# A change to a kernel

A Trainium2 kernel in raw Bass. Each change is traced through the code before it is run; then its result is given, and at the end why.

## The inputs

From the reference program:

~~~python
D_MODEL = 1024
BATCH = 1
SEQ = 256
DEPTH = 2
GRID_W = 64
CTX_LEN = 256
N_MOD = 6
NORM_EPS = 1e-6
NEG_INF = -1e30
ROPE_BASE = 10000.0
Q_BLOCK = 128
A_HEAD_DIM = 64
A_HEADS = D_MODEL // (2 * A_HEAD_DIM)
A_WIDTH = A_HEADS * A_HEAD_DIM
WIN_ROWS_MAX = 8
WIN_COLS = 16
B_WIDTH = D_MODEL // 2
B_CONV = 31
C_WIDTH = D_MODEL // 2
C_CONV = 3
D_QK_DIM = 64
D_V_DIM = 2 * D_QK_DIM
D_HEADS = D_MODEL // (4 * D_QK_DIM)
D_QK_COLS = D_HEADS * 2 * D_QK_DIM
D_WIDTH = D_HEADS * D_V_DIM
EVEN_IN = 3 * A_WIDTH + 2 * B_WIDTH
EVEN_OUT = A_WIDTH + B_WIDTH
ODD_IN = 3 * C_WIDTH + 2 * D_QK_COLS + D_WIDTH
ODD_OUT = C_WIDTH + D_WIDTH
N_GROUPS = 4
EXPERTS_PER_GROUP = 8
N_EXPERTS = N_GROUPS * EXPERTS_PER_GROUP
TOP_K = 2
D_EXPERT = D_MODEL // 4
N_EVEN = (DEPTH + 1) // 2
N_ODD = DEPTH // 2
kernel_name = "hybrid_natten_conformer_shortconv_diffattn_hmoe_dit"
_drawn_inputs = setup_inputs
def setup_inputs(seed: int = 0) -> dict:
    key = jax.random.key(seed)
    ks = iter(jax.random.split(key, 32))
    def nrm(shape, scale):
        return jax.random.normal(next(ks), shape, jnp.float32) * scale
    return {
        "x": nrm((BATCH, SEQ, D_MODEL), 1.0),
        "c": nrm((BATCH, D_MODEL), 1.0),
        "ctx": nrm((BATCH, CTX_LEN, D_MODEL), 1.0),
        "c_ctx": nrm((D_MODEL,), 1.0),
        "w_mod": nrm((DEPTH, D_MODEL, N_MOD * D_MODEL), D_MODEL ** -0.5),
        "b_mod": nrm((DEPTH, N_MOD * D_MODEL), 0.02),
        "norm_mix": 1.0 + nrm((DEPTH, D_MODEL), 0.05),
        "norm_ffn": 1.0 + nrm((DEPTH, D_MODEL), 0.05),
        "norm_final": 1.0 + nrm((D_MODEL,), 0.05),
        "even_w_in": nrm((N_EVEN, D_MODEL, EVEN_IN), D_MODEL ** -0.5),
        "even_w_out": nrm((N_EVEN, EVEN_OUT, D_MODEL), EVEN_OUT ** -0.5),
        "even_rpb": nrm((N_EVEN, A_HEADS, 2 * WIN_ROWS_MAX - 1, 2 * WIN_COLS - 1), 0.02),
        "even_dw": nrm((N_EVEN, B_CONV, B_WIDTH), B_CONV ** -0.5),
        "even_dw_b": nrm((N_EVEN, B_WIDTH), 0.01),
        "even_ln_g": 1.0 + nrm((N_EVEN, B_WIDTH), 0.05),
        "even_ln_b": nrm((N_EVEN, B_WIDTH), 0.01),
        "odd_w_in": nrm((N_ODD, D_MODEL, ODD_IN), D_MODEL ** -0.5),
        "odd_w_out": nrm((N_ODD, ODD_OUT, D_MODEL), ODD_OUT ** -0.5),
        "odd_conv": nrm((N_ODD, C_CONV, C_WIDTH), C_CONV ** -0.5),
        "odd_lambda": nrm((N_ODD, 4, D_QK_DIM), 0.1),
        "odd_subln": 1.0 + nrm((N_ODD, D_V_DIM), 0.05),
        "moe_wg": nrm((DEPTH, D_MODEL, N_GROUPS), D_MODEL ** -0.5),
        "moe_bg": nrm((DEPTH, N_GROUPS), 0.01),
        "moe_we": nrm((DEPTH, D_MODEL, N_EXPERTS), D_MODEL ** -0.5),
        "moe_be": nrm((DEPTH, N_EXPERTS), 0.01),
        "moe_w1": nrm((DEPTH, N_EXPERTS, D_MODEL, D_EXPERT), D_MODEL ** -0.5),
        "moe_w3": nrm((DEPTH, N_EXPERTS, D_MODEL, D_EXPERT), D_MODEL ** -0.5),
        "moe_w2": nrm((DEPTH, N_EXPERTS, D_EXPERT, D_MODEL), D_EXPERT ** -0.5),
    }
def setup_inputs(seed=0):
    import zlib
    import numpy as np
    out = dict(_drawn_inputs(seed))
    spreads = {}
    factors = {'even_rpb': 3.094, 'odd_subln': 2.754}
    for name, (base, spread) in spreads.items():
        noise = np.random.default_rng([zlib.crc32(name.encode()), seed]).standard_normal(out[name].shape)
        drawn = base * np.exp(spread * noise) if base else spread * noise
        out[name] = jnp.asarray(drawn.astype(out[name].dtype))
    for name, factor in factors.items():
        out[name] = (out[name] * factor).astype(out[name].dtype)
    return out
~~~

## The kernel

This version passes the check below. Parts that the changes do not touch are left out, as marked.

~~~python
from contextlib import ExitStack
import numpy as np
import concourse.bass as bass
from concourse import mybir
F32 = mybir.dt.float32
I32 = mybir.dt.int32
F16 = mybir.dt.float16
ALU = mybir.AluOpType
ACT = mybir.ActivationFunctionType
AX = mybir.AxisListType
P = 128
D = 1024
# ... lines 13 to 28 left out
EXPERTS = GROUPS * PER_GROUP
BLK = 256
RING = 12
SLOT = NCH * BLK
PER_LOOP = 4
CAP = 64
NBLK = TOK // CAP
# ... lines 36 to 38 left out
C_ID, C_SWAP, C_TRI, C_ONE, C_REV, C_IOTA, C_VAL, C_POW, C_OFF = 0, 128, 256, 384, 512, 640, 704, 720, 752
C_END = 756
LATENT, CONTEXT = 0, 1
def constants():
# ... lines 43 to 62 left out
    axis, half, f = (i % 64) // 32, (i % 32) // 16, i % 16
    ang = (place[axis] * inv[f][:, None]).astype(np.float32)
# ... lines 65 to 78 left out
def psum_plan():
    jobs = []
    def add(name, who, wide=1):
# ... lines 82 to 109 left out
    for v in (1, 0):
        add(("mod", 0, v), "dve")
# ... lines 112 to 118 left out
    for what, b, _ in EVEN_BLOCKS[2:]:
# ... lines 120 to 124 left out
    for n in range(UNITS):
# ... lines 126 to 132 left out
        if n in MOD_AFTER:
            add(("mod",) + MOD_AFTER[n], "dve")
# ... lines 135 to 138 left out
    add(("mod", 1, 2), "dve")
# ... lines 140 to 146 left out
    add(("mod", 1, 4), "act")
# ... lines 148 to 150 left out
    add(("mod", 1, 3), "dve")
# ... lines 152 to 189 left out
    add(("mod", 1, 5), "act")
# ... lines 191 to 193 left out
    plan, drained, last_of_bank, at = {}, {"act": 0, "dve": 0}, {}, 0
    for n, (name, who, wide) in enumerate(jobs):
# ... lines 196 to 198 left out
        plan[name] = dict(n=n, bank=banks[0], wide=wide, full=n + 1, who=who, drained=drained[who],
                          before=[last_of_bank[b] for b in banks if b in last_of_bank])
# ... lines 201 to 203 left out
    return plan
def slots_before():
    at, n = {}, 0
    blocks = [(("in0", i), 1) for i in range(len(EVEN_BLOCKS))]
    for name, slots in (("mod01", 4), blocks[0], ("mod00", 4), *blocks[1:], ("mod", 4 * len(MOD_ORDER)), ("mod12", 4),
# ... lines 209 to 218 left out
def ring_place(base, i, q, k):
    if isinstance(i, int) and i == 0 and (q, k) in FIRST:
# ... lines 221 to 223 left out
    final = isinstance(i, int) and (i, q) == (LAST_GROUP, PER_LOOP - 1)
# ... lines 225 to 227 left out
def trunk(nc, A):
    plan = psum_plan()
    at = slots_before()
    ctx = ExitStack()
    with ctx:
# ... lines 233 to 238 left out
        RH = sb("RH", [P, 4096])
# ... lines 240 to 242 left out
        modrow = sb("modrow", [P, MOD_PER_LAYER, BLK])
        grow = sb("grow", [P, 2, BLK])
        const = sb("const", [P, C_END])
# ... lines 246 to 256 left out
        idx = sb("idx", [P, NBLK, 2, EXPERTS], I32)
        sidx = sb("sidx_all", [P, 24], I32)
        extra_i = sb("extra_i", [1, 2, EXPERTS // PER_LOOP], I32)
        ps = ctx.enter_context(nc.psum_tensor("ps", [P, BANKS, 512], F32))
        ident = const[:, C_ID:C_ID + P]
        swap = const[:, C_SWAP:C_SWAP + P]
        reverse = const[:, C_REV:C_REV + P]
        ones = const[:, C_ONE:C_ONE + P]
        iota = const[:, C_IOTA:C_IOTA + CAP]
# ... lines 266 to 296 left out
        XG = RH[:, 0:2048].rearrange("p (b d) -> p b d", b=4)
# ... lines 298 to 308 left out
        GIDXX, SIDXX = sidx[:, 12:13], sidx[:, 14:15]
# ... lines 310 to 352 left out
        dve_drained = sem("dve_drained")
# ... lines 354 to 358 left out
        ld_const, ld_x, ld_ctx, ld_c, ld_bmod, ld_rows, ld_grow, ld_router, ld_lam, ld_rot, ld_final = (
            sem(n) for n in ("ld_const", "ld_x", "ld_ctx", "ld_c", "ld_bmod", "ld_rows", "ld_grow", "ld_router",
                             "ld_lam", "ld_rot", "ld_final"))
# ... lines 362 to 391 left out
        gidx_ready, sidx_ready = sem("gidx_ready"), sem("sidx_ready")
        gathered = [sem(f"gathered{i}") for i in range(4)]
        scattered = [sem(f"scattered{i}") for i in range(2)]
        xT_full, xT_ready = sem("xT_full"), sem("xT_ready")
# ... lines 396 to 418 left out
        tokens = [P * tiles_of[l] for l in (0, 1)]
        hrow = [nc.dram_tensor(f"hrow{l}", [2 * tokens[l], 512], F32).ap() for l in (0, 1)]
        gate_row = {(l, v): nc.dram_tensor(f"gate_row{l}{v}", [2, D], F32).ap() for l in (0, 1) for v in (2, 5)}
        pair_out = [nc.dram_tensor(f"pair_out{l}", [4 * tokens[l], 512], F32).ap() for l in (0, 1)]
# ... lines 423 to 431 left out
        def bank_of(name):
            bank, wide = plan[name]["bank"], plan[name]["wide"]
            return ps[:, bank, :] if wide == 1 else ps[:, bank:bank + wide, :]
        def full(eng, *name):
            eng.wait_ge(psum_full, plan[name]["full"])
            return bank_of(name)
        def drained(eng, *name):
            job = plan[name]
            eng.wait_ge(act_drained if job["who"] == "act" else dve_drained, job["drained"])
        def job_after(i, q, k):
            return (i, q + k) if q + k < PER_LOOP else (i + 1, q + k - PER_LOOP)
        def extra_counts(eng, l, i):
            word = eng.value_load(extra_i[0:1, l, i:i + 1] if isinstance(i, int) else
                                  extra_i[0:1, l, bass.ds(i, 1)], min_val=0, max_val=4095)
# ... lines 446 to 451 left out
        def bias_row(eng, v):
            bias = A["b_mod"][1].rearrange("(v j n) -> v j n", j=4, n=BLK)
            for s in (LATENT, CONTEXT):
                eng.dma_start(modrow[s:P:32, v, :], bias[v]).then_inc(ld_bias1[v], 16)
                if v in (1, 4):
                    name = "norm_mix" if v == 1 else "norm_ffn"
                    eng.dma_start(grow[s:P:32, v // 4, :],
                                  A[name][1].rearrange("(j n) -> j n", n=BLK)).then_inc(ld_bias1[v], 16)
        def store_gate(eng, l, v):
            for s in (LATENT, CONTEXT)[:2 - l]:
                eng.dma_start(gate_row[l, v][s, :].rearrange("(j n) -> j n", n=BLK),
                              modrow[s:P:32, v, :]).then_inc(gate_stored[l, v], 16)
        def position_bias(eng, h):
            rpb = A["even_rpb"]
            rows, cols = rpb.shape[2:]
            for half, row in ((0, 5), (1, 4)):
                src = bass.AP(rpb.tensor, (h * rows + row) * cols + WIN_COLS - GRID_W,
# ... lines 469 to 484 left out
        def _(sp):
            sp.dma_start(const[:, :], A["consts"]).then_inc(ld_const, 16)
# ... lines 487 to 494 left out
            def columns(w, b, rows="features"):
                w = w[:, b * BLK:(b + 1) * BLK]
                def halves(slot):
                    for a in (0, 1):
                        rows_a = w[512 * a:512 * (a + 1), :]
                        yield (slot[:, 1024 * a:1024 * (a + 1)].rearrange("p (j n) -> p j n", n=BLK),
# ... lines 501 to 512 left out
            def experts(l):
                base = at[f"moe{l}"]
                assert slots_filled[0] == base
                def weight(slot, landing, i, q, k):
                    e = i * PER_LOOP + q
                    one = slice(e, e + 1) if isinstance(e, int) else bass.ds(e, 1)
# ... lines 519 to 572 left out
            for i, (_, _, b) in enumerate(EVEN_BLOCKS):
                if i == 5:
                    drained(sp, "col", 0, 0)
                    bias_row(sp, 0)
                    bias_row(sp, 1)
                columns(A["even_w_in"][0], b, rows="tiles")
                if i == 0:
                    modulation(0, (0,))
            for l, v in MOD_ORDER[:3]:
                modulation(l, (v,))
            sp.wait_ge(max_ready, 2)
            for h in (4, 5):
                position_bias(sp, h)
            modulation(0, (5,))
            drained(sp, "mod", 0, 2)
            store_gate(sp, 0, 2)
            sp.wait_ge(max_ready, 6)
            for h in (6, 7):
                position_bias(sp, h)
            modulation(1, (0, 1))
            sp.wait_ge(gate_stored[0, 2], 32)
            bias_row(sp, 2)
            for v in (3, 4):
                drained(sp, "col", 0, v)
                bias_row(sp, v)
            modulation(1, (2,))
            drained(sp, "mod", 0, 5)
            store_gate(sp, 0, 5)
            for b in range(4):
                columns(A["even_w_out"][0], b, rows="tiles")
            sp.wait_ge(gate_stored[0, 5], 32)
            bias_row(sp, 5)
            modulation(1, (4,))
            experts(0)
            modulation(1, (3,))
            for i, (_, _, b) in enumerate(ODD_BLOCKS):
                if i == 2:
                    sp.wait_ge(y_back[0], 16)
                columns(A["odd_w_in"][0], b, rows="tiles")
            for b in range(4):
                columns(A["odd_w_out"][0], b, rows="tiles")
            modulation(1, (5,))
            experts(1)
            sp.wait_ge(stored, 32)
        @block.tensor
        def _(pe):
            order = iter(plan)
            used = [0]
            def open_bank(*name):
                assert next(order) == name, name
                for before in plan[name]["before"]:
                    drained(pe, *before)
                return bank_of(name)
            def close(mm):
                mm.then_inc(psum_full, 1)
            free_due = [0]
            def free(k):
                free_due[0] += k
            def freed(mm):
                if free_due[0]:
                    mm.then_inc(ring_free, free_due[0])
                    free_due[0] = 0
            def slot(n):
                pe.wait_ge(landed[n % RING], 32 * (n // RING + 1))
                return ring[:, n % RING, :].rearrange("p (c n) -> p c n", n=BLK)
            def modulation(l, v, first, give=4):
                bank = open_bank("mod", l, v)
                pe.wait_ge(c_silu, 1)
                for c in range(NCH):
                    if c % 2 == 0:
                        w = slot(first + c // 2).rearrange("p c n -> p (c n)").rearrange("p (r n) -> p r n", r=2)
                    for j in range(4):
                        mm = pe.matmul(bank[32 * j:32 * j + 32, 0:BLK], csilu[:, c, :], w[:, c % 2, BLK * j:BLK * (j + 1)],
                                       start=(c == 0), stop=(c == NCH - 1))
                        if c == 0 and j == 0:
# ... lines 648 to 653 stand in the diff
                    pe.wait_ge(row_scale, 2 * l + (1 if v == 1 else 2))
                else:
                    drained(pe, "mod", l, v)
                pick = ident.rearrange("p (j k) -> p j k", j=4)[:, :, 0:2]
                for hf in (0, 1):
                    mm = pe.matmul(bank[:, 8 * hf:8 * hf + 8].rearrange("p (j s) -> p j s", j=4),
                                   modrow[:, v, P * hf:P * (hf + 1)], pick, start=True, stop=True)
                    freed(mm)
                close(mm)
            def transpose_tile(k, t):
                pe.wait_ge(x_normed, h_before[k] + NORM_ORDER[k].index(t) + 1)
                for a in (0, 1):
                    bank = open_bank("hT", k, t, a)
                    for j in range(4):
                        mm = pe.transpose(bank[:, P * j:P * (j + 1)], H[:, t, 512 * a + P * j:512 * a + P * (j + 1)], ident)
                        freed(mm)
                    close(mm)
            def by_feature(bank, w, ft, moving, modulated=None, stream=None):
                for c in range(NCH):
                    if stream is not None and c % 2 == 0:
                        drained(pe, "xT", stream, c // 2)
                    if modulated is not None:
                        pe.wait_ge(hT_latent, NCH * modulated + c + 1)
                        pe.wait_ge(hT_context, NCH * modulated + c + 1)
                    mm = pe.matmul(bank, w[:, c, P * ft:P * (ft + 1)], moving[:, c, :],
                                   start=(c == 0), stop=(c == NCH - 1))
                    if c == 0:
                        freed(mm)
                return mm
            def by_token(bank, w, tiles, chunk_of):
                for i, t in enumerate(tiles):
                    for c in range(NCH):
                        mm = pe.matmul(bank[:, BLK * i:BLK * (i + 1)], chunk_of(c, t), w[:, c, :],
                                       start=(c == 0), stop=(c == NCH - 1))
                        if c == 0:
                            freed(mm)
                return mm
            def feature_logits(l, t):
                k = 1 + 2 * l
                for a in (0, 1):
                    drained(pe, "hT", k, t, a)
                pe.wait_ge(ld_router, 16 * 6 * (l + 1))
                bank = open_bank("lgT", l, t)
                for c in range(NCH):
                    p = 64 * (c % 2)
                    mm = pe.matmul(bank[p:p + 64, 0:P], WR[:, c, :], hT[:, c, P * t:P * (t + 1)],
                                   start=(c < 2), stop=(c >= NCH - 2))
                    freed(mm)
                close(mm)
            def token_logits(l, t):
                bank = open_bank("lg", l, t)
                drained(pe, "lgT", l, t)
                n = GROUPS + EXPERTS
                for p in (0, 64):
                    mm = pe.matmul(bank[:, 0:n], LT[:, t, :], ident[:, p:p + n], start=(p == 0), stop=(p == 64))
                close(mm)
            def tile_rows(l, t):
                for a in (0, 1):
                    bank = open_bank("h2", l, t, a)
                    for j in range(4):
                        mm = pe.transpose(bank[:, P * j:P * (j + 1)], hT[:, 4 * a + j, P * t:P * (t + 1)], ident)
                        freed(mm)
                    close(mm)
            def out_of(bank, source, chunks, w, t, h):
                for b in (2 * h, 2 * h + 1):
                    for c in chunks:
                        mm = pe.matmul(bank[:, BLK * (b % 2):BLK * (b % 2 + 1)], source[:, c % 4, P * t:P * (t + 1)], w[b][:, c, :],
                                       start=(c == 0 and b % 2 == 0), stop=(c == NCH - 1), skip_group_check=True)
                        freed(mm)
                return mm
            def norm_and_logits(l, early, half):
                k = 1 + 2 * l
                half(0)
                transpose_tile(k, 1)
                for t in early:
# ... lines 729 to 771 left out
            def experts(l):
                n0, base = EXPERTS * l, at[f"moe{l}"]
                def emptied(bank):
                    names = list(plan)[:plan["slots", l, 1]["n"] + 1]
                    drained(pe, *[n for n in names if plan[n]["bank"] <= bank < plan[n]["bank"] + plan[n]["wide"]][-1])
                def T(i, q, start=False):
                    n, b = i * PER_LOOP + (n0 + q), q % 2
                    pe.wait_ge(gathered[q % 4], (i + ((n0 + q) // 4 + 1)) * 16)
                    if not start:
                        pe.wait_ge(xT_ready, n - 1)
                    for j in range(4):
                        mm = pe.transpose(ps[:, b, P * j:P * (j + 1)], XG[:, q % 4, j:512:4], ident)
                        if j == 0:
                            freed(mm)
                    mm.then_inc(xT_full, 1)
                def weight(i, q, k, wait=True):
                    if isinstance(i, int) and i == 0 and (q, k) in SPARE:
# ... lines 789 to 803 left out
                def up(w, xt, bank):
                    for c in range(NCH):
                        for k in (0, 1):
                            mm = pe.matmul(bank[CAP * k:CAP * (k + 1), 0:BLK], xt(c),
                                           w[k][:, BLK * c:BLK * (c + 1)], start=(c == 0), stop=(c == NCH - 1))
                    return mm
                def Hd(i, q):
# ... lines 811 to 813 left out
                    for f in (0, 1):
                        mm = pe.transpose(ps[:, 4, 128 * b + CAP * f:128 * b + CAP * (f + 1)],
                                          HID[:, b, f:BLK:2], ident[0:CAP, 0:CAP])
                        if f == 0:
                            freed(mm)
                    mm.then_inc(hidT_full, 1)
                def Dn(i, q):
                    n, b = i * PER_LOOP + (n0 + q), q % 2
                    pe.wait_ge(hidT_ready, n + 1)
                    w = weight(i, q, 2)
                    down(w, lambda f: HT[:, b, f, :], ps[:, 5 + b, :]).then_inc(y_full, 1)
                def down(w, ht, bank):
                    for f in (0, 1):
                        for k in (0, 1):
                            mm = pe.matmul(bank[CAP * k:CAP * (k + 1), :], ht(f),
                                           w[:, D * f + 512 * k:D * f + 512 * (k + 1)],
                                           start=(f == 0), stop=(f == 1))
                            freed(mm)
                    return mm
                def more(i, q, count):
                    w = [weight(i, q, k, wait=False) for k in (0, 1)]
                    bank = ps[:, 7, :]
                    with pe.If(count > 0):
                        with pe.Fori(0, count):
                            pe.wait_ge(x_y_ready, pe.snap(extras))
                            pe.reg_add(extras, extras, 1)
                            x = pe.snap(extras)
                            pe.wait_ge(x_gathered, x * 16)
                            for j in range(4):
                                mm = pe.transpose(bank[:, P * j:P * (j + 1)], XGX[:, j:512:4], ident)
                            mm.then_inc(x_xT_full, 1)
                            pe.wait_ge(x_xT_ready, x)
                            up(w, lambda c: XTX[:, c % 4, c // 4, :], bank).then_inc(x_up_full, 1)
                            pe.wait_ge(x_hid_ready, x)
                            pe.sem_inc(pe_passed, 1)
                            for f in (0, 1):
                                mm = pe.transpose(bank[:, CAP * f:CAP * (f + 1)], HIDX[:, f:BLK:2],
                                                  ident[0:CAP, 0:CAP])
                            mm.then_inc(x_hidT_full, 1)
                            pe.wait_ge(x_hidT_ready, x)
                            down(weight(i, q, 2), lambda f: HTX[:, f, :], bank).then_inc(x_y_full, 1)
                def used(i, q, ks):
                    first = isinstance(i, int) and i == 0
                    free(sum(not (first and (q, k) in HELD) for k in ks))
                def step(i, q, count, ahead=True):
                    if ahead:
                        T(*job_after(i, q, 1))
                    Hd(i, q - 1)
                    U(i, q)
                    more(i, q, count)
                    used(i, q, (0, 1))
                    Dn(i, q - 1)
                    used(i, q - 1, (2,))
                emptied(0)
                T(0, 0, start=(l == 0))
                emptied(1)
                T(0, 1, start=(l == 0))
                emptied(2)
                U(0, 0, start=(l == 0))
                for bank in range(3, BANKS):
                    emptied(bank)
                pe.wait_ge(extra_ready, l + 1)
                c = extra_counts(pe, l, 0)
                more(0, 0, c[0])
                used(0, 0, (0, 1))
                for q in range(1, PER_LOOP):
                    step(0, q, c[q])
                with pe.Fori(1, LAST_GROUP) as i:
                    c = extra_counts(pe, l, i)
                    for q in range(PER_LOOP):
                        step(i, q, c[q])
                c = extra_counts(pe, l, LAST_GROUP)
                for q in range(PER_LOOP):
                    step(LAST_GROUP, q, c[q], ahead=(q < PER_LOOP - 1))
                Hd(LAST_GROUP, PER_LOOP - 1)
                Dn(LAST_GROUP, PER_LOOP - 1)
                used(LAST_GROUP, PER_LOOP - 1, (2,))
                pe.wait_ge(y_ready, n0 + EXPERTS)
                pe.wait_ge(x_y_ready, pe.snap(extras))
            pe.wait_ge(ld_const, 16)
# ... lines 894 to 904 stand in the diff
                        pe.wait_ge(hT_latent, c + 1)
                        pe.wait_ge(hT_context, c + 1)
                    mm = pe.matmul(bank, first_w[:, c, P * ft:P * (ft + 1)], hT[:, c, :],
                                   start=(c == 0), stop=(c == NCH - 1))
                    freed(mm)
                return mm
            close(first_block(open_bank("u", 0, 0), 0, range(NCH), scaled=True))
            bank = bank_of(("u", 0, 1))
            for name in plan["u", 0, 1]["before"]:
                drained(pe, *name)
            first_block(bank, 1, range(4))
            modulation(0, 0, at["mod00"], give=0)
            first_block(bank, 1, range(4, NCH - 1))
            columns_of(0, 0)
            open_bank("u", 0, 1)
            close(first_block(bank, 1, (NCH - 1,)))
            w = slot(at["in0", 1])
            bank = open_bank("g", 0, 0)
            close(by_feature(bank, w, 0, hT, modulated=1))
            bank = open_bank("shift rows")
            pe.wait_ge(shift_copied, 1)
            for c in range(NCH):
                g = c % 4
                mm = pe.matmul(bank[32 * g:32 * g + 32, 0:BLK], shift32[:, c, :], first_w[:, c, :],
                               start=(c < 4), stop=(c >= 4))
            close(mm)
            free(1 + 4)
            bank = open_bank("g", 0, 1)
            close(by_feature(bank, w, 1, hT))
            free(1)
            bank = open_bank("shift")
            drained(pe, "shift rows")
            for ft in (0, 1):
                mm = pe.matmul(bank[:, 8 * ft:8 * ft + 8].rearrange("p (j s) -> p j s", j=4), shift_rows[:, P * ft:P * (ft + 1)],
                               ident.rearrange("p (j k) -> p j k", j=4)[:, :, 0:2], start=True, stop=True)
                freed(mm)
            close(mm)
            bank = open_bank("chan")
            pe.wait_ge(ld_rows, 16 * 5)
            for c in range(4):
                mm = pe.transpose(bank[:, 40 * c:40 * c + 37], chan_rows[0:37, P * c:P * (c + 1)], ident[0:37, 0:37])
                freed(mm)
            close(mm)
            def scores(n):
                ft, qt = n // 4, n % 4
                bank = open_bank("S", n)
                drained(pe, "q", ft // 2, ft % 2)
                drained(pe, "k", ft // 2, ft % 2)
                k0 = 0 if qt < 2 else SEQ
                for hh in (0, 1):
                    p = slice(A_DIM * hh, A_DIM * (hh + 1))
                    mm = pe.matmul(bank[:, hh, k0:TOK], QK[p, ft, P * qt:P * (qt + 1)], QK[p, 4 + ft, k0:TOK],
                                   start=True, stop=True)
                close(mm)
            for i, (what, b, _) in list(enumerate(EVEN_BLOCKS))[2:]:
                if (what, b) == ("v", 0):
                    for n in range(S_AHEAD):
                        scores(n)
                w = slot(at["in0", i])
                if what == "v":
                    for tp in (0, 1):
                        bank = open_bank(what, b, tp)
                        close(by_token(bank, w, (2 * tp, 2 * tp + 1), lambda c, t: hT[:, c, P * t:P * (t + 1)]))
                else:
                    for ft in (0, 1):
                        bank = open_bank(what, b, ft)
                        close(by_feature(bank, w, ft, hT))
                free(1)
            def probs_T(n):
                bank = open_bank("PT", n)
                pe.wait_ge(probs_ready, n + 1)
                for hh in (0, 1):
                    for kt in range(0 if n % 4 < 2 else 2, 4):
                        mm = pe.transpose(bank[:, hh, P * kt:P * (kt + 1)], PROBS[n % 3][:, hh, P * kt:P * (kt + 1)], ident)
                        freed(mm)
# ... lines 980 to 996 left out
            for n in range(UNITS):
# ... lines 998 to 1004 left out
                if n in MOD_AFTER:
                    modulation(*MOD_AFTER[n], at["mod"] + 4 * next(mods))
# ... lines 1007 to 1048 left out
            def stream_T(s):
                banks = [open_bank("xT", s, i) for i in range(4)]
                for t in (2 * s + 1, 2 * s):
                    pe.wait_ge(x_normed, h_before[2] + NORM_ORDER[2].index(t) + 1)
                    for i in range(4):
                        for r in (0, 1):
                            c, at_t = 2 * i + r, SEQ * r + P * (t % 2)
                            mm = pe.transpose(banks[i][:, at_t:at_t + P], H[:, t, P * c:P * (c + 1)], ident)
# ... lines 1057 to 1068 left out
            def diff_probs_T(n):
                bank = open_bank("DPT", n)
                pe.wait_ge(probs_ready, UNITS + n + 1)
                for kt in range(4):
                    mm = pe.transpose(bank[:, P * kt:P * (kt + 1)], DP[:, 2 * (n % 2), P * kt:P * (kt + 1)], ident)
# ... lines 1074 to 1083 left out
            in1 = {(what, b): at["in1"] + i for i, (what, b, _) in enumerate(ODD_BLOCKS)}
# ... lines 1085 to 1135 left out
            banks = {(t, h): bank_of(("out", 1, t, h)) for t in (1, 0) for h in (0, 1)}
# ... lines 1137 to 1140 left out
            for t, h in banks:
                for before in plan["out", 1, t, h]["before"]:
                    drained(pe, *before)
                out_of(banks[t, h], CV, range(4), w, t, h)
            for g in (0, 1):
                bank = open_bank("DT", g)
                for n in range(4):
                    pe.wait_ge(o_scaled, 4 * g + n + 1)
                    mm = pe.transpose(bank[:, P * n:P * (n + 1)], OD[:, 4 * g + n, :], ident)
# ... lines 1150 to 1165 left out
        def _(act):
# ... lines 1167 to 1184 left out
            for s in (LATENT, CONTEXT):
                act.dma_start(modrow[s:P:32, :, :],
                              A["b_mod"][0].rearrange("(v j n) -> j v n", j=4, n=BLK)).then_inc(ld_bmod, 16)
                for k, name in enumerate(("norm_mix", "norm_ffn")):
                    act.dma_start(grow[s:P:32, k, :], A[name][0].rearrange("(j n) -> j n", n=BLK)).then_inc(ld_bmod, 16)
# ... lines 1190 to 1259 left out
            def tile_rows(l, t):
# ... lines 1261 to 1263 left out
                act.dma_start(hrow[l][2 * P * t:2 * P * (t + 1), :].rearrange("(p r) d -> p (r d)", r=2),
# ... lines 1265 to 1281 left out
            def experts(l):
                n0 = EXPERTS * l
                def copy_xT(i, q):
                    n, b = i * PER_LOOP + (n0 + q), q % 2
                    act.wait_ge(xT_full, n + 1)
                    act.activation(XT[:, b, :, :, :].rearrange("p j a s -> p (j a s)"), ps[:, b, :],
                                   ACT.Copy).then_inc(xT_ready, 1)
                def silu(i, q):
                    n, b = i * PER_LOOP + (n0 + q), q % 2
                    act.wait_ge(up_full, n + 1)
                    act.activation(SA[:, b, :], ps[0:CAP, 2 + b, 0:BLK], ACT.Silu).then_inc(gate_ready, 1)
# ... lines 1293 to 1297 left out
                def more(q, count):
                    bank = ps[:, 7, :]
                    with act.If(count > 0):
                        with act.Fori(0, count):
# ... lines 1302 to 1306 left out
                            act.activation(SAX, bank[0:CAP, 0:BLK], ACT.Silu).then_inc(x_gate_ready, 1)
# ... lines 1308 to 1365 left out
            def exps(n):
                act.wait_ge(max_ready, n + 1)
                bank = bank_of(("S", n))
# ... lines 1369 to 1373 left out
            for what, b, _ in EVEN_BLOCKS[1:]:
# ... lines 1375 to 1378 left out
                for f in (0, 1):
# ... lines 1380 to 1395 left out
                    else:
                        bank = full(act, what, b, f)
                        drain(V[:, 2 * f:2 * f + 2, BLK * b:BLK * (b + 1)], bank.rearrange("p (t n) -> p t n", t=2))
# ... lines 1399 to 1433 left out
            drained(act, "mod", 1, 2)
# ... lines 1435 to 1441 left out
            drain(late_mod, full(act, "mod", 1, 4)[:, 0:BLK])
# ... lines 1443 to 1454 left out
            def diff_exps(n):
                act.wait_ge(max_ready, UNITS + n + 1)
                for m in (0, 1):
                    drain(DP[:, 2 * (n % 2) + m, :], ps[:, plan["DS", n, m]["bank"], :], ACT.Exp,
# ... lines 1459 to 1470 left out
            for b in (0, 1):
                for f in (0, 1):
                    bank = full(act, "dv", b, f)
                    drain(V[:, 2 * f:2 * f + 2, BLK * b:BLK * (b + 1)], bank.rearrange("p (t n) -> p t n", t=2))
# ... lines 1475 to 1495 left out
            drain(late_mod, full(act, "mod", 1, 5)[:, 0:BLK])
# ... lines 1497 to 1506 left out
        def _(dve):
# ... lines 1508 to 1513 left out
            step(dve.tensor_copy(zero_one[:, 0, :], const[:, C_TRI:C_TRI + P]), wait=False)
            step(dve.tensor_copy(zero_one[:, 1, :], ones))
            def modulation(l, v):
                bank = full(dve, "mod", l, v)
# ... lines 1518 to 1521 left out
                done(dve.tensor_tensor(modrow[:, v, :], bank[:, 0:BLK], modrow[:, v, :], ALU.add))
                if v in (1, 4):
                    drained(dve, "mod", l, v)
                    dve.scalar_tensor_tensor(out=modrow[:, v, :], in0=modrow[:, v, :], scalar=1.0,
                                             in1=grow[:, v // 4, :], op0=ALU.add, op1=ALU.mult).then_inc(row_scale, 1)
            def late_modulation(v):
                drained(dve, "mod", 1, v)
# ... lines 1529 to 1558 left out
            def gated_half(l, t, h):
                i = 2 * NORM_ORDER[1 + 2 * l].index(t) + h
                before = xu_mix[l] - 2 * tiles_of[l]
                bank = full(dve, "out", l, t, h)
                gate_loaded(dve, l, 2)
                if i >= 2:
                    dve.wait_ge(x_updated, before + i - 1)
# ... lines 1566 to 1589 left out
            def route(l):
# ... lines 1591 to 1620 left out
                for k in (0, 1):
                    step(dve.tensor_tensor(rows_of[:, k * T:(k + 1) * T, :, :],
                                           choices[:, k, 0:T, :].unsqueeze(2).broadcast_to([P, T, 2, EXPERTS]),
                                           const[:, C_VAL + 8 * k:C_VAL + 8 * k + 2 * T].rearrange("p (t v) -> p t v", v=2)
# ... lines 1625 to 1633 left out
                before = (0, NBLK)[l]
# ... lines 1635 to 1643 left out
                done(dve.tensor_scalar(idx[:, 0, :, :].rearrange("p v e -> p (v e)"), bank[:, 0:2 * EXPERTS],
                                       const[:, C_OFF:C_OFF + 1], None, ALU.add))
# ... lines 1646 to 1660 left out
                step(dve.tensor_tensor(packed[0:1, :], blocks[0:1, :], const[0:1, C_POW:C_POW + EXPERTS], ALU.mult))
                step(dve.tensor_reduce(words[0:1, :], packed[0:1, :].rearrange("p (w e) -> p w e", e=PER_LOOP), AX.X, ALU.add))
                bank = full(dve, "slots", l, 1)
                done(dve.tensor_scalar(idx[:, 1:n_blocks, :, :].rearrange("p b v e -> p (b v e)"),
                                       bank[:, 0:2 * EXPERTS * (n_blocks - 1)],
                                       const[:, C_OFF:C_OFF + 1], None, ALU.add))
# ... lines 1667 to 1670 left out
            def experts(l):
                n0 = EXPERTS * l
                def hidden(i, q):
                    n, b = i * PER_LOOP + (n0 + q), q % 2
                    dve.wait_ge(gate_ready, n + 1)
                    dve.tensor_tensor(HID[:, b, :], SA[:, b, :], ps[CAP:P, 2 + b, 0:BLK], ALU.mult).then_inc(hid_ready, 1)
# ... lines 1677 to 1681 left out
                def more(q, count):
                    bank = ps[:, 7, :]
                    with dve.If(count > 0):
                        with dve.Fori(0, count):
# ... lines 1686 to 1688 left out
                            dve.tensor_tensor(HIDX, SAX, bank[CAP:P, 0:BLK], ALU.mult).then_inc(x_hid_ready, 1)
# ... lines 1690 to 1753 left out
            done(dve.tensor_copy(shift_rows, full(dve, "shift rows")[:, 0:BLK]))
# ... lines 1755 to 1885 left out
                        dve.tensor_tensor(x, x, r, ALU.add).then_inc(rot_ready, 1)
            def conv_halves(n):
                for what, b, ft in CONV_WITH[n]:
                    ct = 2 * b + ft
                    if what == "cu":
                        drained(dve, "cc", b, ft)
                        done(dve.tensor_tensor(CU[:, ct, 1:1 + SEQ], full(dve, "cu", b, ft)[:, 0:SEQ], CC[:, ct, :], ALU.mult))
                        drained(dve, "cu", b, ft)
                        for k in range(3):
                            z, w = CU[:, ct, k:k + SEQ], chan[:, ct, 34 + k:35 + k]
                            if k == 0:
                                step(dve.tensor_scalar(CV[:, ct, :], z, w, None, ALU.mult))
                            else:
                                step(dve.scalar_tensor_tensor(out=CV[:, ct, :], in0=z, scalar=w, in1=CV[:, ct, :],
                                                              op0=ALU.mult, op1=ALU.add))
                    elif what == "cb":
                        done(dve.tensor_tensor(CV[:, ct, :], full(dve, "cb", b, ft)[:, 0:SEQ], CV[:, ct, :], ALU.mult))
            def diff_output(n):
                done(dve.tensor_copy(OD[:, n, :], full(dve, "DO", n)[:, 0:P]))
                drained(dve, "DO", n)
                dve.tensor_tensor_reduce(ODD_JUNK[:, n, :], OD[:, n, :], OD[:, n, :], 1.0, 0.0, ALU.mult, ALU.add,
                                         dss[:, n:n + 1]).then_inc(o_squared, 1)
            rotated("dq")
            rotated("dk")
            diff_maxima(0)
            diff_maxima(1)
            diff_normalise(0)
            conv_halves(-1)
            for n in range(2 * D_HEADS):
                if n + 1 < 2 * D_HEADS:
                    diff_normalise(n + 1)
                if n + 2 < 2 * D_HEADS:
                    diff_maxima(n + 2)
                if n >= 1:
                    diff_output(n - 1)
                conv_halves(n)
            diff_output(2 * D_HEADS - 1)
            dve.wait_ge(o_root, 1)
            step(dve.reciprocal(drstd, droot))
            for n in range(2 * D_HEADS):
                dve.tensor_scalar(OD[:, n, :], OD[:, n, :], drstd[:, n:n + 1], None, ALU.mult).then_inc(o_scaled, 1)
            for h in (0, 1):
                gated_half(1, 1, h)
            normed_tile(3, 1)
            norm_and_logits(1, ())
            route(1)
            late_modulation(5)
            experts(1)
            combine_pair(1, 0)
            for t in (1, 0):
                final_tile(t)
        @block.gpsimd
        def _(pool):
            step = chained(pool, pool_step)
            step(pool.memset(WR[:, :, :], 0.0), wait=False)
            step(pool.memset(modrow[:, :, :], 0.0), wait=False)
            pool.memset(grow[:, :, :], 0.0).then_inc(zeroed, 1)
            pool.memset(RM[:, :], 0.0).then_inc(z_clear, 1)
            def mask(h):
                pool.wait_ge((ld_bias if h < 4 else ld_bias_late)[h % 4], 32)
                for half in (0, 1):
                    b = BIAS[64 * half:64 * half + 64, h % 4, :, :]
                    lo, hi = b[:, :, 0:48], b[:, :, 16:64]
                    step(pool.affine_select(out=lo, in_=lo, compare_op=ALU.is_ge, fill=NEG, base=-55,
                                            pattern=[[0, 6], [1, 48]], channel_multiplier=1))
                    ins = pool.affine_select(out=hi, in_=hi, compare_op=ALU.is_ge, fill=NEG, base=54,
                                             pattern=[[0, 6], [-1, 48]], channel_multiplier=-1)
                    if half == 0:
                        step(ins)
                    else:
                        ins.then_inc(bias_ready, 1)
                pool.wait_ge(bias_ready, h + 1)
            extras = pool.alloc_register("pool_extras")
            pool.reg_mov(extras, 0)
            def experts(l):
# ... lines 1961 to 1974 stand in the diff
                                            bounds_check=2 * tokens[l] - 1, oob_is_err=False).then_inc(gathered[q % 4], 16)
                def scatter(i, q):
                    n, b = i * PER_LOOP + (n0 + q), q % 2
                    pool.wait_ge(y_ready, n + 1)
                    e = i * PER_LOOP + q
                    col = idx[:, 0, 1, e:e + 1] if isinstance(e, int) else idx[:, 0, 1, bass.ds(e, 1)]
                    pool.tensor_copy(SIDX[b], col).then_inc(sidx_ready, 1)
                    pool.wait_ge(sidx_ready, n + 1)
                    pool.sem_inc(pool_passed, 1)
                    pool.indirect_dma_start(out=pair_out[l], out_offset=bass.IndirectOffsetOnAxis(ap=SIDX[b], axis=0),
                                            in_=YS[:, b, :], in_offset=None, bounds_check=4 * tokens[l] - 1,
                                            oob_is_err=False).then_inc(scattered[b], 16)
                def stored(x):
                    with pool.If(x > 0):
                        pool.wait_ge(x_scattered, x * 16)
                def fetch(e, k):
                    x = pool.snap(extras)
                    stored(x)
                    for v, dst in ((0, GIDXX), (1, SIDXX)):
                        pool.tensor_copy(dst, idx[:, bass.ds(k + 1, 1), v, bass.ds(e, 1)]
                                         .rearrange("p b e -> p (b e)")).then_inc(x_gidx, 1)
                    pool.wait_ge(x_gidx, x * 2 + 2)
                    pool.sem_inc(pool_passed, 1)
                    pool.indirect_dma_start(out=XGX, out_offset=None, in_=hrow[l],
                                            in_offset=bass.IndirectOffsetOnAxis(ap=GIDXX, axis=0),
                                            bounds_check=2 * tokens[l] - 1, oob_is_err=False).then_inc(x_gathered, 16)
                def finish():
                    pool.reg_add(extras, extras, 1)
                    x = pool.snap(extras)
                    pool.wait_ge(x_y_ready, x)
                    pool.sem_inc(pool_passed, 1)
                    pool.indirect_dma_start(out=pair_out[l],
                                            out_offset=bass.IndirectOffsetOnAxis(ap=SIDXX, axis=0),
                                            in_=YSX, in_offset=None, bounds_check=4 * tokens[l] - 1,
                                            oob_is_err=False).then_inc(x_scattered, 16)
                def ahead(i, q, count):
                    with pool.If(count > 0):
                        fetch(i * PER_LOOP + q, 0)
                def more(i, q, count):
                    with pool.If(count > 0):
                        with pool.If(count > 1):
                            with pool.Fori(0, count - 1) as k:
                                finish()
                                fetch(i * PER_LOOP + q, k + 1)
                        finish()
                def one(i, q, counts, last=False, first=False):
                    if not last:
                        gather(i + 1, q)
                    more(i, q, counts[q])
                    if q + 1 < PER_LOOP:
                        ahead(i, q + 1, counts[q + 1])
                    elif not last:
                        ahead(i + 1, 0, extra_counts(pool, l, i + 1)[0])
# ... lines 2028 to 2034 stand in the diff
                for q in range(PER_LOOP):
                    one(0, q, counts, first=(q == 0))
                with pool.Fori(1, LAST_GROUP) as i:
                    counts = extra_counts(pool, l, i)
                    for q in range(PER_LOOP):
                        one(i, q, counts)
                counts = extra_counts(pool, l, LAST_GROUP)
                for q in range(PER_LOOP):
                    one(LAST_GROUP, q, counts, last=True)
                scatter(LAST_GROUP, PER_LOOP - 1)
                for b in (0, 1):
                    pool.wait_ge(scattered[b], 16 * (n0 + EXPERTS) // 2)
                stored(pool.snap(extras))
            for h in range(4):
                mask(h)
            for b in (0, 1):
                for f in (0, 1):
                    ct = 2 * b + f
                    drained(pool, "g", b, f)
                    z = Z[:, ct, :, PAD:PAD + SEQ]
                    pool.tensor_tensor(z, z, SG[:, ct % 2, :].rearrange("p (s t) -> p s t", s=2), ALU.mult).then_inc(gated_in, 1)
            for h in range(4, A_HEADS):
                mask(h)
            experts(0)
            pool.sem_inc(pairs_stored, 1)
            experts(1)
            pool.sem_inc(pairs_stored, 1)
_INS = ["x", "c", "ctx", "c_ctx", "w_mod", "b_mod", "norm_mix", "norm_ffn", "norm_final",
        "even_w_in", "even_w_out", "even_rpb", "even_dw", "even_dw_b", "even_ln_g", "even_ln_b",
        "odd_w_in", "odd_w_out", "odd_conv", "odd_lambda", "odd_subln",
        "moe_wg", "moe_bg", "moe_we", "moe_be", "moe_w1", "moe_w3", "moe_w2"]
def kernel(**inputs):
    import concourse.bacc as _bacc
    from concourse.bass_utils import run_bass_kernel_spmd as _run
    nc = _bacc.Bacc("TRN2", target_bir_lowering=False, num_devices=1)
    consts, rotary = constants()
    arrays, aps = {}, {}
    for name, a in [(n, inputs[n]) for n in _INS] + [("consts", consts), ("rotary", rotary)]:
        a = np.ascontiguousarray(a)
        arrays[f"in_{name}"] = a
        aps[name] = nc.dram_tensor(f"in_{name}", a.shape, mybir.dt.from_np(a.dtype), kind="ExternalInput").ap()
    aps["out"] = nc.dram_tensor("out_x", (1, SEQ, D), F32, kind="ExternalOutput").ap()
    trunk(nc, aps)
    r = _run(nc, [arrays], core_ids=[0])
    return r.results[0]["out_x"]
~~~

## The check

Each version is built for the chip and then run in the instruction-level simulator with its race detector on. The run must end, and the outputs must be finite and agree with the reference within bounds. A version can fail by a data race, a semaphore race, a deadlock, NaN or inf, wrong values, a read of memory that it has not written, or a refusal by the build. The simulator fills memory that was never written with NaN and refuses most reads of bytes that still belong to an earlier tile.

## Change 1, to the kernel above

~~~diff
--- before.py
+++ after.py
@@ -648,6 +648,11 @@
                             freed(mm)
                 close(mm)
                 free(give)
+            def warm(name, n):
+                for before in plan[name]["before"]:
+                    drained(pe, *before)
+                for _ in range(n):
+                    pe.matmul(bank_of(name)[:, BLK:2 * BLK], ident, const[:, 0:BLK], start=True, stop=True)
             def columns_of(l, v):
                 bank = open_bank("col", l, v)
                 if v in (1, 4):
@@ -894,11 +899,10 @@
             for t in NORM_ORDER[0]:
                 transpose_tile(0, t)
             modulation(0, 1, at["mod01"])
+            warm(("u", 0, 0), 2)
             columns_of(0, 1)
+            warm(("u", 0, 0), 2)
             first_w = slot(at["in0", 0])
-            def warm(bank, n):
-                for _ in range(n):
-                    pe.matmul(bank[:, BLK:2 * BLK], ident, const[:, 0:BLK], start=True, stop=True)
             def first_block(bank, ft, chunks, scaled=False):
                 for c in chunks:
                     if scaled:
@@ -1961,14 +1965,17 @@
                 n0 = EXPERTS * l
                 pool.wait_ge(h_stored, 16 * (4 if l == 0 else 6))
                 drained(pool, "slots", l, 0)
+                def first_gather(q):
+                    pool.indirect_dma_start(out=XG[:, q, :], out_offset=None, in_=hrow[l],
+                                            in_offset=bass.IndirectOffsetOnAxis(ap=idx[:, 0, 0, q:q + 1], axis=0),
+                                            bounds_check=2 * tokens[l] - 1, oob_is_err=False).then_inc(gathered[q], 16)
                 def gather(i, q):
                     n = i * PER_LOOP + (n0 + q)
-                    if not (isinstance(i, int) and i == 0):
-                        pool.wait_ge(xT_full, n - 3)
+                    pool.wait_ge(xT_full, n - 3)
                     e = i * PER_LOOP + q
                     col = idx[:, 0, 0, e:e + 1] if isinstance(e, int) else idx[:, 0, 0, bass.ds(e, 1)]
                     pool.tensor_copy(GIDX[q % 4], col).then_inc(gidx_ready, 1)
-                    pool.wait_ge(gidx_ready, n + 1)
+                    pool.wait_ge(gidx_ready, n + 1 - PER_LOOP * (l + 1))
                     pool.sem_inc(pool_passed, 1)
                     pool.indirect_dma_start(out=XG[:, q % 4, :], out_offset=None, in_=hrow[l],
                                             in_offset=bass.IndirectOffsetOnAxis(ap=GIDX[q % 4], axis=0),
@@ -2028,7 +2035,7 @@
                     if not first:
                         scatter(i, q - 1)
                 for q in range(PER_LOOP):
-                    gather(0, q)
+                    first_gather(q)
                 pool.wait_ge(extra_ready, l + 1)
                 counts = extra_counts(pool, l, 0)
                 ahead(0, 0, counts[0])
~~~

### Trace

1. The hunks, in order.
 - PE, before `columns_of`: a new `warm(name, n)` waits for every job in `plan[name]["before"]`, then issues `n` matmuls of `ident` with `const[:, 0:256]` into columns 256 to 511 of that job's bank.
 - PE start: `warm(("u", 0, 0), 2)` is called before and after `columns_of(0, 1)`, and the old `warm(bank, n)` is removed.
 - Pool: new `first_gather(q)` takes offsets straight from `idx[:, 0, 0, q:q+1]`, writes `XG[:, q, :]`, and increments `gathered[q]` by 16. It has no `GIDX` copy, no `gidx_ready`, no `pool_passed`.
 - Pool `gather`: the `xT_full` wait becomes unconditional, and the `gidx_ready` target drops by `PER_LOOP * (l + 1)`.
 - Pool start of `experts`: `first_gather(q)` replaces `gather(0, q)`.

2. Operands of `warm`. The stationary operand is 128x128 and the moving one 128x256, so the output is [128, 256] F32, 1 KiB in a 2 KiB bank. `pe.wait_ge(ld_const, 16)` stands ahead, so all of `const` is loaded. The output is PSUM, the only memory that TensorE writes. Each matmul has `start=True, stop=True`, so no group stays open.

3. Does warm data leak into ("u", 0, 0)? `first_block(open_bank("u", 0, 0), 0, range(NCH), scaled=True)` writes the whole bank from `hT[:, c, :]`, with `start=(c == 0)`. The Trainium skill's PSUM page says `first_mm` clears the bits of the whole bank and overwrites; the write covers columns 256 to 511 too. MATMULs complete in program order, so the warm results land first. No reader comes before `close`, because `full` waits for `psum_full` at that job's count and `warm` never increments it.

4. Could `warm` strike a bank still being read? Its waits are the same `before` list that `open_bank` uses. Eight hT jobs come first (four tiles, two halves), then mod 0 1, col 0 1 and u 0 0, in the order PE opens them. With eight rotating banks, u 0 0 follows an hT job two banks on from mod 0 1's. The bank assignment lines themselves are not printed. `drained(pe, *before)` closes the read-before-write question.

5. Could the first `warm` deadlock, by waiting for something that needs col 0 1? Its predecessor is an hT drain of norm 0. `modulation(0, 1, ...)` has already passed `open_bank`, which waits for an hT drain of the same kind, and `columns_of(0, 1)` waits for another. Were such drains dependent on col 0 1, the earlier version would stop there. Chunk scaling has its own counters, `hT_latent` and `hT_context`, which `first_block` awaits later. The drain counts are cumulative in plan order, and hT jobs come before mod and col in it. No cycle appears.

6. Bookkeeping in `warm`. It calls `bank_of`, not `open_bank`, so `next(order)` is not consumed and the name assertion still holds. Ring slots freed by `free(give)` stay in `free_due` until the next `freed(mm)`; `warm` neither increments `ring_free` nor reads the ring. The old `warm` has no caller in any printed line; a caller in the omitted PE lines cannot be ruled out and is not assumed.

7. `first_gather`, the offset. `idx` is [128, NBLK, 2, 32] I32, so the operand is one int32 per partition, [128, 1], at element `q` of block 0, value 0. The old path copied that very column to `GIDX[q]`, also a one-column slice, so values and shape agree. Destination: `XG` is four blocks of 512 columns, and q is 0 to 3.

8. Who orders the offset write before the DMA's read? DVE's `done(dve.tensor_scalar(idx[:, 0, :, :]...` drains ("slots", l, 0), and Pool runs `drained(pool, "slots", l, 0)` before the first trigger. The DMA page places semaphore waits on the issuing sequencer, before dispatch. The removed `gidx_ready` wait guarded only the Pool copy, which is gone too. `h_stored` still precedes the reads of `hrow[l]`.

9. Does dropping `pool_passed` starve a waiter? Four increments per layer disappear. Every printed use is an increment, and fetch and finish make its total depend on the data. No wait on it is printed; omitted lines cannot settle this further.

10. Is `idx` rewritten while the DMA still reads it? Within a layer DVE later writes `idx[:, 1:n_blocks]`, which starts 64 elements beyond block 0: disjoint. Block 0 is rewritten in `route(1)`. Before that, PE's `T` waits `gathered`, then come `xT_full`, up, ACT's `gate_ready`, and DVE's `hidden` waiting `gate_ready`. DVE is therefore behind all four reads.

11. Is `XG` overwritten early? The old `gather(0, q)` skipped the `xT_full` wait, so no cross-engine wait was lost; `gidx_ready` was incremented by Pool itself. The entry order is still set by `h_stored` and `drained`, in the same lines.

12. Semaphore counts for `gidx_ready`. Layer 0, first `gather(1, 0)`: n = 4, target 4 + 1 - 4 = 1, its own increment. Middle, i = 4, q = 2: n = 18, target 15, the fifteenth copy. Last n = 31: target 28, and 28 copies were made. Layer 1 first: n = 36, target 36 + 1 - 8 = 29, right after 28. Last n = 63: target 56 = 28 + 28. Each is exact.

13. The unconditional `xT_full` wait. `gather` is now called only as `gather(i + 1, q)`, hence group 1 or above. `gather(1, 0)` in layer 0 waits for 1: expert 0's transpose out of `XG[:, 0]`. In layer 1, n = 36 waits for 33, expert 32's transpose. PE reaches both from `first_gather` data alone, so neither wait is circular.

14. `gathered` counts. `T(0, q)` waits for 16 in layer 0. In layer 1 it waits for (0 + 9) * 16 = 144: eight completions from layer 0 plus one `first_gather`. Those match.

15. `GIDX[q]` reuse. In layer 0, `gather(1, q)` is its first writer. In layer 1 the last reader was layer 0's final gather into that slot. PE awaited that DMA through `gathered` before its transpose, and `pool.wait_ge(xT_full, n - 3)` follows it.

16. Weighing. No fault was found. The riskiest new accesses are the DMA's direct read of `idx`, closed by `drained(pool, "slots", l, 0)`, and the early matmul into u 0 0's bank, closed by `drained(pe, *before)`. Residual doubt lies in omitted lines that might call the old `warm` or wait on `pool_passed`. The forecast is a pass.

Verdict before the run: it passes the check (chance of passing: 85 in 100).

### Result

The version passed the check. It also gave the right result on a Trainium2 chip.

## Why change 1 passed

A near version failed with a data race:

~~~text
PsumBankConflict: PSUM bank conflict (core 0): DVE READ(ps) and the earlier PE WRITE(ps) both use PSUM bank 0, partitions 0-31, and nothing orders them: the earlier instruction is PE instruction #66 and engine DVE is only synchronized with PE instructions through #64.
Prior Instruction I-819 :  PE Matmult out=[dt.float32@ps_set+256:[[4096, 128], [1, 256]]] in=[dt.float32@const_set:[[756, 128], [1, 256]], dt.float32@const_set:[[756, 128], [1, 128]]] start_tensor_calc=True stop_tensor_calc=True tile_size=(128, 128) tile_position=(0, 0) 
[cut]
~~~

From that version to this one:

~~~diff
--- before.py
+++ after.py
@@ -650,4 +650,6 @@
                 free(give)
             def warm(name, n):
+                for before in plan[name]["before"]:
+                    drained(pe, *before)
                 for _ in range(n):
                     pe.matmul(bank_of(name)[:, BLK:2 * BLK], ident, const[:, 0:BLK], start=True, stop=True)
@@ -898,7 +900,7 @@
                 transpose_tile(0, t)
             modulation(0, 1, at["mod01"])
-            warm(("mod", 0, 1), 2)
+            warm(("u", 0, 0), 2)
             columns_of(0, 1)
-            warm(("mod", 0, 1), 2)
+            warm(("u", 0, 0), 2)
             first_w = slot(at["in0", 0])
             def first_block(bank, ft, chunks, scaled=False):
~~~

The easiest place to break is a `warm` matmul put between `modulation(0, 1, ...)` and `columns_of(0, 1)`. `close` has then already raised `psum_full`, so DVE may be reading mod 0 1 through `bank[:, 0:BLK]`.

The near version warmed that same bank. Its message names PE instruction #66, likely the second matmul of the first `warm`: the output is at `ps_set+256` and both inputs are `const`. DVE was ordered only through #64, likely the matmul that `close` marked. Columns 256 to 511 are disjoint from DVE's 0 to 255, but the Trainium skill's PSUM page says two engines collide on one bank and quadrant whatever the columns. The message's bank 0, partitions 0-31, is such a pair.

This version warms ("u", 0, 0) instead, a job not yet closed, so no consumer has been told to read it. `drained(pe, *before)` makes PE wait for the bank's previous reader before the first write. `first_block(open_bank("u", 0, 0), ...)` then overwrites the warm results with `start=(c == 0)`.

On Pool, `drained(pool, "slots", l, 0)` precedes the DMA that reads `idx` directly, and `gidx_ready` drops by 4 in layer 0 and 8 in layer 1, the copies removed so far. The near version on a chip is not run.

The trace in hindsight. The forecast was right, on sound grounds. Step 4 decided it: `drained(pe, *before)` orders the early write; step 3 adds that no reader starts before `close`.

Step 13 is false where it says PE reaches both waits "from `first_gather` data alone": `T(0, 0)` also follows `emptied(0)`, and in layer 1 it waits for `xT_ready` at 31 (32 - 1). Those depend on earlier drains and on layer 0, so the wait is still not circular.

Steps 4 and 5 inferred the banks, whose plan lines are left out, from the order in which PE opens its jobs; bank 0 for mod 0 1 in the message fits eight hT jobs before it. Step 8 relied on the left-out line binding `bank` to the slots job. The pass settles the doubts of steps 6 and 9 for this run: no missing `warm` caller, no starved `pool_passed` waiter.

To carry over. When a filler matmul is added to a PSUM bank, check by bank and quadrant, not by columns, that no job already closed in that bank is still being read, and that the write waits for the bank's previous reader.
